# A change to a kernel

A Trainium2 kernel in Tile. Each change is traced through the code before it is run; then its result is given, and at the end why.

## The inputs

From the reference program:

~~~python
D_MODEL = 1024
BATCH = 1
SEQ = 512
DEPTH = 2
D_FF = 2816
GDN_HEADS = 8
GDN_DK = 128
GDN_DV = 128
CONV_K = 4
CHUNK = 64
MLA_HEADS = 8
Q_LORA = 384
KV_LORA = 256
QK_NOPE = 128
QK_ROPE = 64
V_HEAD = 128
ROPE_THETA = 10000.0
Q_BLOCK = 128
EPS = 1e-6
N_MOD = 9
GDN_QK = GDN_HEADS * GDN_DK
GDN_V = GDN_HEADS * GDN_DV
GDN_CONV_C = 2 * GDN_QK + GDN_V
MLA_QK = QK_NOPE + QK_ROPE
IN_SIZES = (GDN_CONV_C, GDN_V, GDN_HEADS, GDN_HEADS, Q_LORA, KV_LORA, QK_ROPE, D_MODEL, D_MODEL)
N_IN = GDN_CONV_C + GDN_V + 2 * GDN_HEADS + Q_LORA + KV_LORA + QK_ROPE + 2 * D_MODEL
kernel_name = 'hybrid_gdn_mla_macaron_adaln'
~~~

The reference program's inputs, by name, type and shape:

~~~text
x: float32 [1, 512, 1024]
c: float32 [1, 1024]
positions: int32 [1, 512]
ada_w: float32 [2, 1024, 9216]
ada_b: float32 [2, 9216]
norm_ffn1: float32 [2, 1024]
ffn1_w1: float32 [2, 1024, 2816]
ffn1_w3: float32 [2, 1024, 2816]
ffn1_w2: float32 [2, 2816, 1024]
norm_mix: float32 [2, 1024]
w_in: float32 [2, 1024, 6864]
gdn_conv: float32 [2, 4, 3072]
gdn_a_log: float32 [2, 8]
gdn_dt_bias: float32 [2, 8]
gdn_out_gain: float32 [2, 128]
mla_q_lat_gain: float32 [2, 384]
mla_kv_lat_gain: float32 [2, 256]
mla_w_q_up: float32 [2, 384, 1536]
mla_w_kv_up: float32 [2, 256, 2048]
mla_q_norm: float32 [2, 192]
mla_k_norm: float32 [2, 192]
w_branch_a: float32 [2, 1024, 1024]
w_branch_b: float32 [2, 1024, 1024]
w_out: float32 [2, 1024, 1024]
norm_ffn2: float32 [2, 1024]
ffn2_w1: float32 [2, 1024, 2816]
ffn2_w3: float32 [2, 1024, 2816]
ffn2_w2: float32 [2, 2816, 1024]
~~~

## The kernel

This version passes the check below. Parts that the changes do not touch are left out, as marked.

~~~python
import math
from contextlib import ExitStack
import concourse.bass as bass
import concourse.tile as tile
from concourse import mybir
from concourse._compat import with_exitstack
F32 = mybir.dt.float32
F32R = mybir.dt.float32r
I32 = mybir.dt.int32
AF = mybir.ActivationFunctionType
ALU = mybir.AluOpType
AX = mybir.AxisListType
P = 128
SEQ = 512
D = 1024
KT = D // P
NT = SEQ // P
DEPTH = 2
DFF = 2816
FT = DFF // P
THIRDS = ((0, 8), (8, 16), (16, 22))
HEADS = 8
NI = HEADS * NT
QL = 3
KL = 2
NOPE = 128
ROPE = 64
QK = NOPE + ROPE
PAIRS = HEADS // 2
EPS = 1e-6
NEG = -1e30
HALVES = ((0, 256), (256, 512))
FULL = ((0, 512),)
FILL_INVERT = (12, 12, 12, 12, 12, 12, 12, 8, 8, 8)
FILL_DELTA = ((0, 2, 2), (2, 2, 2), (2, 2, 2), (2, 2, 2))
FILL_ATTEND = (0, 0, 0, 0, 0, 5, 5, 5)
FILL_ATTEND_LAST = (2,) * 8
NORM_AT = (1, 3)
BEGIN = "kkkwwwwwwkwkkkk"
BEGIN_PE = (1, 2)
WQ, WK, WV, WZ, WLAT, WMISC, WGA, WGB = 0, 8, 16, 24, 32, 37, 38, 46
N_WIN = 54
V_NORM, V_ADAB, V_CONV, V_OG, V_QLG, V_KVG, V_QN, V_KN, V_ALOG, V_DTB, V_QPE, V_KPE = (
    0, 24, 96, 192, 193, 196, 198, 199, 200, 208, 216, 280)
N_VEC = 344
C_ID, C_NEG, C_NEGT, C_INVF = 0, 128, 256, 384
N_CONST = 416
BUFS = {
    "raw": 2, "wlo": 3, "whi": 3, "hhi": 1, "hlo": 1, "A": 2, "O": 8, "M": 1, "L": 5, "c3": 5, "cv": 3, "g": 7,
    "s1": 6, "vec": 2, "mod": 2, "nr": 4, "nv": 4, "sc4": 2, "ssq": 2, "sso": 2, "som": 2, "mx": 4, "smx": 4,
    "ss": 2, "scl": 2, "rk": 2, "acc": 3, "sm": 2, "sc": 2, "po": 1,
}
ALIGN = {"hhi": 2048, "hlo": 2048, "A": 2048, "L": 512, "O": 256, "whi": 256, "wlo": 256}
class Trunk:
    def __init__(self, ctx, tc, aps):
        self.tc = tc
        self.nc = tc.nc
        self.ap = aps
        self.sb = ctx.enter_context(tc.tile_pool(name="sb", bufs=1))
        self.ps = ctx.enter_context(tc.tile_pool(name="ps", bufs=1, space=bass.MemoryType.PSUM))
        self.count = 0
        self.pin = False
        self.units, self.body, self.ahead = [], None, None
        self.queue = []
    def order(self, i):
        return self.tc.keep_in_program_order(i)
    def mm(self, *a, **k):
        i = self.nc.tensor.matmul(*a, **k)
        if self.pin:
            self.tc.keep_in_program_order(i)
    def tr(self, *a, **k):
        i = self.nc.tensor.transpose(*a, **k)
        if self.pin:
            self.tc.keep_in_program_order(i)
    def t(self, tag, shape, dt=F32):
        self.count += 1
        return self.sb.tile(list(shape), dt, tag=tag, name=f"{tag}_{self.count}", bufs=BUFS.get(tag, 1),
                            align_bytes=ALIGN.get(tag))
    def p(self, tag, shape=(P, SEQ)):
        self.count += 1
        return self.ps.tile(list(shape), F32, tag=tag, name=f"{tag}_{self.count}", bufs=BUFS[tag])
    def slab(self, src, n, place=None):
        nc = self.nc
        raw = self.t("raw", [P, 1024])
        hi, lo = place or (self.t("whi", [P, 1024], F32R), self.t("wlo", [P, 1024], F32R))
        nc.sync.dma_start(raw[:, :n], src)
        for a in range(0, n, 512):
            s = slice(a, min(a + 512, n))
            nc.scalar.copy(hi[:, s], raw[:, s])
            nc.vector.tensor_sub(lo[:, s], raw[:, s], hi[:, s].bitcast(F32))
        return hi, lo
    def mm3(self, out, w, x, start, stop):
        nc = self.nc
        self.mm(out, w[0], x[0], start=start, stop=False)
        self.mm(out, w[0], x[1], start=False, stop=False)
        self.mm(out, w[1], x[0], start=False, stop=stop)
    def split(self, hi, lo, src, scale=None):
        nc = self.nc
        if scale is None:
            nc.scalar.copy(hi, src)
            nc.vector.tensor_sub(lo, src, hi.bitcast(F32))
        else:
            nc.scalar.activation(hi, src, AF.Identity, scale=scale)
            nc.vector.scalar_tensor_tensor(lo, src, scale, hi.bitcast(F32), ALU.mult, ALU.subtract)
    def proj(self, out, w, acts, cols=(0, 512), ks=None):
        a, b = cols
        n = len(acts)
        for k in range(n) if ks is None else ks:
            xh, xl = acts[k]
            ws = slice(k * P, (k + 1) * P)
            self.mm3(out[:, a:b], (w[0][:, ws], w[1][:, ws]), (xh[:, a:b], xl[:, a:b]), k == 0, k == n - 1)
    def proj_steps(self, out, w, acts):
        for k in range(len(acts)):
            self.proj(out, w, acts, ks=(k,))
            yield
    def run_unit(self, unit):
        load, body = unit
        for _ in body(load()):
            pass
    def fill(self, n):
        for _ in range(n):
            while True:
                if self.body is None:
                    if not self.units:
                        return
                    load, body = self.units.pop(0)
                    self.body = body(self.ahead or load())
                    self.ahead = self.units[0][0]() if self.units else None
                if next(self.body, 0) != 0:
                    break
                self.body = None
    def fill_all(self):
        while self.units or self.body:
            self.fill(1)
    def hacts(self):
        return [(self.hhi[:, k, :], self.hlo[:, k, :]) for k in range(KT)]
    def setup(self):
        nc = self.nc
        self.one = self.t("ones", [P, 1])
        nc.vector.memset(self.one, 1.0)
        self.ones = self.one[:].to_broadcast([P, P])
        self.x = self.t("M", [P, KT, SEQ])
        self.condb = self.t("condb", [P, D])
        for k in range(0, KT, 2):
            nc.sync.dma_start(self.x[:, k:k + 2, :], self.ap["x"][:, k:k + 2, :])
        ct = self.t("ct", [P, KT])
        nc.sync.dma_start(ct, self.ap["c"])
        nc.sync.dma_start(self.condb, self.ap["crow"].to_broadcast([P, D]))
        self.cond = self.t("cond", [P, KT])
        self.const = self.t("const", [P, N_CONST])
        self.ident = self.const[:, C_ID:C_ID + P]
        self.neg = self.const[:, C_NEG:C_NEG + P]
        self.negt = self.const[:, C_NEGT:C_NEGT + P]
        nc.sync.dma_start(self.ident, self.ap["consts"][:, C_ID:C_ID + P])
        return ct
    def setup_late(self):
        nc = self.nc
        nc.sync.dma_start(self.const[:, P:], self.ap["consts"][:, P:])
        upper = self.t("s1", [P, P])
        nc.sync.dma_start(upper, self.ap["upper"])
        self.upper = self.t("upper", [P, P], F32R)
        nc.vector.tensor_copy(self.upper, upper)
    def rope_tables(self):
        nc = self.nc
        half = ROPE // 2
        n = NT * half
        pi_ = self.t("pos_i", [P, NT], I32)
        pos = self.t("pos", [P, NT])
        nc.sync.dma_start(pi_, self.ap["positions"])
        self.order(nc.vector.tensor_copy(pos, pi_))
        ang = self.t("s1", [P, n])
        for i in range(NT):
            nc.vector.tensor_scalar(ang[:, i * half:(i + 1) * half], self.const[:, C_INVF:C_INVF + half],
                                    pos[:, i:i + 1], None, ALU.mult)
        magic = 1.5 * 2.0 ** 23
        k = self.t("s1", [P, n])
        nc.vector.tensor_scalar(k, ang, 1.0 / (2.0 * math.pi), magic, ALU.mult, ALU.add)
        nc.vector.tensor_scalar(k, k, magic, None, ALU.subtract)
        r = self.t("s1", [P, n])
        two_pi = 2.0 * math.pi
        c1 = 6.28125
        c2 = 1.93500518798828125e-3
        c3 = two_pi - c1 - c2
        nc.vector.scalar_tensor_tensor(r, k, -c1, ang, ALU.mult, ALU.add)
        nc.vector.scalar_tensor_tensor(r, k, -c2, r, ALU.mult, ALU.add)
# ... lines 186 to 195 left out
    def layer_vectors(self, l):
        nc = self.nc
        vec = self.t("vec", [P, N_VEC])
        nc.sync.dma_start(vec, self.ap["vec"][l])
        mod = self.t("mod", [P, 72])
        return vec, mod
    def ada_block(self, l, j, i, mod):
        raw = self.t("L", [P, D])
        self.nc.sync.dma_start(raw, self.ap["ada_w"][l, j, i])
        o = j * KT + i
        self.order(self.nc.vector.scalar_tensor_tensor(raw, raw, 1.0, self.condb, ALU.mult, ALU.mult,
                                                       accum_out=mod[:, o:o + 1]))
    def ada_block_pe(self, i, out):
        raw = self.t("L", [P, KT, P])
        self.nc.sync.dma_start(raw, self.ap["ada_s"][i])
        for k in range(KT):
            self.mm(out, raw[:, k, :], self.cond[:, k:k + 1], start=k == 0, stop=k == KT - 1)
    def ada_chunk(self, l, j, vec, mod):
        def step(i):
            self.ada_block(l, j, i, mod)
            if i == KT - 1:
                o = j * KT
                self.nc.vector.tensor_add(mod[:, o:o + KT], mod[:, o:o + KT], vec[:, V_ADAB + o:V_ADAB + o + KT])
        return [lambda i=i: step(i) for i in range(KT)]
    def tick(self, n=1):
        for _ in range(n):
            if self.queue:
                self.queue.pop(0)()
    def drain(self):
        while self.queue:
            self.queue.pop(0)()
    def set_gain(self, j, vec, mod):
        gain = self.t(f"gain{j}", [P, KT])
        o = (3 * j + 1) * KT
        self.nc.vector.scalar_tensor_tensor(gain, mod[:, o:o + KT], 1.0,
                                            vec[:, V_NORM + j * KT:V_NORM + (j + 1) * KT], ALU.add, ALU.mult)
        return gain
    def set_gate(self, j, mod):
        gate = self.t(f"gate{j}", [P, KT])
        self.nc.vector.tensor_scalar(gate, mod[:, (3 * j + 2) * KT:(3 * j + 3) * KT], 0.5, 0.5, ALU.mult, ALU.add)
        return gate
    def norm_square(self, k, cols):
        nc = self.nc
        a, b = cols
        if k == 0:
            if a == 0:
                self.ss = self.t("g", [P, SEQ])
            nc.scalar.activation(self.ss[:, a:b], self.x[:, k, a:b], AF.Square)
        else:
            sq = self.t("g", [P, SEQ])
            nc.scalar.activation(sq[:, a:b], self.x[:, k, a:b], AF.Square)
            nc.vector.tensor_add(self.ss[:, a:b], self.ss[:, a:b], sq[:, a:b])
    def rsqrt(self, out, a, table=True):
        nc = self.nc
        n = out.shape[-1]
# ... lines 251 to 256 left out
        for _ in range(1 if table else 3):
# ... lines 258 to 260 left out
    def norm_scale(self, cols):
# ... lines 262 to 264 left out
        ps = self.p("sm", [P, n, P])
# ... lines 266 to 274 left out
        yield rb[:].rearrange("p t c -> p (t c)")
    def norm(self, j, gain, mod, cols):
        scale = self.norm_scale(cols)
        for _ in range(2):
            self.pin = cols[0] == 0
            rb = next(scale)
            self.pin = False
            if rb is None:
                yield
        self.norm_apply(j, gain, mod, cols, rb)
    def norm_apply(self, j, gain, mod, cols, rb):
        nc = self.nc
        a, b = cols
# ... lines 288 to 301 left out
    def residual(self, m, ps, gate, cols):
        a, b = cols
        self.nc.vector.scalar_tensor_tensor(self.x[:, m, a:b], ps[:, a:b], gate[:, m:m + 1], self.x[:, m, a:b],
                                            ALU.mult, ALU.add)
# ... lines 306 to 333 left out
    def ffn_early(self, l, w):
        return [self.slab(self.ap[f"{w}_{n}"][l, m].rearrange("p k c -> p (k c)"), 1024)
                for n, m in (("w1", 0), ("w3", 0), ("w1", 1))]
# ... lines 337 to 341 left out
        def up_slab(src, m):
            return self.slab(src[l, m].rearrange("p k c -> p (k c)"), 1024)
# ... lines 344 to 358 left out
        def up(m):
            s1 = up_slab(w1, m)
            s3 = up_slab(w3, m)
            ps1, ps3 = self.p("acc"), self.p("sc")
            self.proj(ps1, s1, acts)
            self.proj(ps3, s3, acts)
            glu(m, ps1, ps3)
            if m > 2:
                self.tick(2)
# ... lines 368 to 380 left out
        def first_begun():
            n = len(early) // 2
            s = up_slab(w3, n)
            for m in range(n):
                glu(m, early[2 * m], early[2 * m + 1])
            ps = self.p("sc")
            self.proj(ps, s, acts)
            glu(n, early[2 * n], ps)
            return n + 1
        def down(i):
            k0, k1 = THIRDS[i]
            xs = [g[k] for k in range(k0, k1)]
            get = lambda m, place=None: self.slab(w2[l, m, :, k0:k1, :].rearrange("p k c -> p (k c)"), (k1 - k0) * P,
                                                  place)
            spare = []
            if i == 2:
                for _ in range(2):
                    sp = self.t("A", [P, 4, 1024], F32R)
                    spare += [(sp[:, 0], sp[:, 1]), (sp[:, 2], sp[:, 3])]
            self.close(get, xs, gate, finish if i == 2 else None, spare, ahead if i == 2 else None)
# ... lines 401 to 409 left out
    def conv(self, ps, vec, tile_index, out):
        nc = self.nc
        w = [vec[:, V_CONV + 4 * tile_index + j:V_CONV + 4 * tile_index + j + 1] for j in range(4)]
        acc = self.t("cv", [P, SEQ])
        nc.scalar.activation(acc, ps, AF.Identity, scale=w[3])
        for j in range(3):
            s = 3 - j
            nc.vector.scalar_tensor_tensor(acc[:, s:], ps[:, :SEQ - s], w[j], acc[:, s:], ALU.mult, ALU.add)
        th = self.t("cv", [P, SEQ])
        nc.scalar.activation(th, acc, AF.Tanh, scale=0.5)
        nc.vector.scalar_tensor_tensor(out, th, 1.0, acc, ALU.add, ALU.mult)
    def token_major(self, src):
        ps = self.p("sm", [P, NT, P])
        for c in range(NT):
            self.tr(ps[:, c, :], src[:, c * P:(c + 1) * P], self.ident)
        return ps
    def sum_squares(self, src, out):
        nc = self.nc
        sq = self.t("g", [P, NT, P])
        nc.scalar.activation(sq, src, AF.Square)
        nc.vector.tensor_reduce(out, sq, axis=AX.X, op=ALU.add)
    def win(self, l, m):
        return self.slab(self.ap["w_in"][l, m].rearrange("p k c -> p (k c)"), 1024)
    def gates(self, misc, vec):
# ... lines 434 to 441 left out
        nc.scalar.activation(S3(th), hc(ROPE), AF.Tanh, scale=0.5)
# ... lines 443 to 447 left out
        nc.scalar.activation(u, u, AF.Exp, scale=-1.0)
# ... lines 449 to 466 left out
        ps = self.p("sm", [P, 2, NI])
# ... lines 468 to 472 left out
        G = t("G")
# ... lines 474 to 480 left out
    def cum_rows(self, gt, h):
        ps = self.p("sm", [P, NT, P])
        for c in range(NT):
            i = h * NT + c
            for part in ("ghi", "glo"):
                self.mm(ps[:, c, :], gt[part][:, i:i + 1].to_broadcast([P, P]), self.upper,
                                      start=part == "ghi", stop=part == "glo")
        return ps
    def decay(self, gt, h, rows):
        nc = self.nc
        hs = slice(h * NT, (h + 1) * NT)
        e = self.t("g", [P, NT, P])
        nc.vector.tensor_sub(e, rows, gt["G"][:, hs].unsqueeze(2).to_broadcast([P, NT, P]))
        nc.gpsimd.tensor_add(e, e, self.neg.unsqueeze(1).to_broadcast([P, NT, P]))
        nc.scalar.activation(e, e, AF.Exp)
        nc.gpsimd.tensor_mul(e, e, gt["kap"][:, hs].unsqueeze(2).to_broadcast([P, NT, P]))
        return e
# ... lines 498 to 512 left out
    def invert(self, mall, tt):
        nc = self.nc
        B = 32
# ... lines 516 to 540 left out
        QUADS = [(slice(16 * i, 16 * i + 16), 16 * i, slice(a * B, (a + 1) * B), slice((a + 1) * B, (a + 2) * B), i, a)
# ... lines 542 to 590 left out
        def qv(i, w):
            if i == 0:
                st["qv"] = self.t("O", [P, 2, SEQ])
            ps = self.p("acc")
            yield from self.proj_steps(ps, w, acts)
            self.conv(ps, vec, (h, 16 + h)[i], st["qv"][:, i, :])
        def z(w):
            ps = self.p("acc")
            yield from self.proj_steps(ps, w, acts)
            zt = self.t("cv", [P, SEQ])
            nc.scalar.activation(zt, ps, AF.Tanh, scale=0.5)
            st["z2"] = self.t("c3", [P, SEQ])
            nc.vector.scalar_tensor_tensor(st["z2"], zt, 1.0, ps, ALU.add, ALU.mult)
# ... lines 604 to 625 left out
        st.update(qT=qT, e=e, kd=kd, vn=vn, osb=self.t("g", [P, NT, P]), state=None)
# ... lines 627 to 668 left out
    def gdn_tail(self, st):
        nc = self.nc
        ssq, osb, z2 = st["ssq"], st["osb"], st["z2"]
        a, m = st["sso"], self.t("som", [P, NT])
        nc.vector.tensor_scalar(ssq, ssq, 4.0 * EPS, EPS * P, ALU.add, ALU.mult)
        nc.vector.scalar_tensor_tensor(a, a, 1.0 / P, ssq, ALU.mult, ALU.add)
        self.rsqrt(m[:], a[:])
        nc.vector.tensor_mul(osb, osb, m[:].unsqueeze(2).to_broadcast([P, NT, P]))
        yield
        ot = self.p("po")
        for c in range(NT):
            self.tr(ot[:, c * P:(c + 1) * P], osb[:, c, :], self.ident)
        nc.vector.scalar_tensor_tensor(z2, ot, self.ogh, z2, ALU.mult, ALU.mult)
        o = self.t("O", [P, 2, SEQ], F32R)
        self.split(o[:, 0, :], o[:, 1, :], z2)
        st["o"] = (o[:, 0, :], o[:, 1, :])
    def latent_units(self, l, vec, ms, out):
# ... lines 686 to 688 left out
        def unit(i, w):
            ps = self.p("acc")
            yield from self.proj_steps(ps, w, acts)
            s2 = self.t("cv", [P, SEQ])
            nc.scalar.activation(s2, ps, AF.Square)
            if i in (0, QL):
                keep["sq"] = s2
            else:
                nc.vector.tensor_add(keep["sq"], keep["sq"], s2)
            la = self.t("L", [P, 2, SEQ], F32R)
            gcol = V_QLG + i
            self.split(la[:, 0, :], la[:, 1, :], ps, vec[:, gcol:gcol + 1])
            out.append((la[:, 0, :], la[:, 1, :]))
            if i in (QL - 1, QL + KL - 1):
                s = self.p("sm", [P, NT, P])
                for c in range(NT):
                    self.mm(s[:, c, :], keep["sq"][:, c * P:(c + 1) * P], self.ones, start=True, stop=True)
                which = 0 if i < QL else 1
                n = (QL, KL)[which] * P
                nc.vector.tensor_scalar(ms[:, which, :], s[:, :, 0], 1.0 / n, EPS, ALU.mult, ALU.add)
        return [(lambda i=i: self.win(l, WLAT + i), lambda w, i=i: unit(i, w)) for i in range(QL + KL)]
    def rope(self, out, x, a, b, heads):
        nc = self.nc
        half = ROPE // 2
        ab = lambda t, lo, n: t[:, lo:lo + n].unsqueeze(1).to_broadcast([P, heads, n])
        sw = self.t("s1", [P, heads, ROPE])
        nc.gpsimd.tensor_mul(out, x, ab(a, 0, ROPE))
        nc.gpsimd.tensor_mul(sw[:, :, 0:half], x[:, :, half:ROPE], ab(b, 0, half))
        nc.gpsimd.tensor_mul(sw[:, :, half:ROPE], x[:, :, 0:half], ab(b, half, half))
        nc.gpsimd.tensor_add(out, out, sw)
    def rope_gains(self, vec, col, tag):
        nc = self.nc
        half = ROPE // 2
        ab = self.t(tag, [P, 2, NT, ROPE])
        a, b = ab[:, 0], ab[:, 1]
        g1 = vec[:, col:col + half].unsqueeze(1).to_broadcast([P, NT, half])
        g2 = vec[:, col + half:col + ROPE].unsqueeze(1).to_broadcast([P, NT, half])
        nc.gpsimd.tensor_mul(a[:, :, 0:half], self.cos, g1)
        nc.gpsimd.tensor_mul(a[:, :, half:], self.cos, g2)
        nc.gpsimd.tensor_mul(b[:, :, 0:half], self.sin, g2)
        nc.gpsimd.tensor_scalar(b[:, :, 0:half], b[:, :, 0:half], -1.0, None, ALU.mult)
        nc.gpsimd.tensor_mul(b[:, :, half:], self.sin, g1)
        return a, b
    def mla_keys_pe(self, misc, vec):
        nc = self.nc
        ka, kb = self.rope_gains(vec, V_KPE, "g")
        kr = self.t("kr", [P, NT, ROPE])
        sspe = self.t("sspe", [P, NT])
        sq = self.t("g", [P, NT, ROPE])
        nc.scalar.activation(sq, misc[:, :, 0:ROPE], AF.Square)
        nc.vector.tensor_reduce(sspe, sq, axis=AX.X, op=ALU.add)
        half = ROPE // 2
        sw = self.t("g", [P, NT, ROPE])
        nc.gpsimd.tensor_mul(kr, misc[:, :, 0:ROPE], ka)
        nc.gpsimd.tensor_mul(sw[:, :, 0:half], misc[:, :, half:ROPE], kb[:, :, 0:half])
        nc.gpsimd.tensor_mul(sw[:, :, half:], misc[:, :, 0:half], kb[:, :, half:])
        nc.gpsimd.tensor_add(kr, kr, sw)
        return kr, sspe
    def mla_make(self, l, pr, lat, mla, st):
        nc = self.nc
        ql, kl = lat[:QL], lat[QL:]
        A = self.t("A", [P, KT, SEQ])
        V = A[:, 6:8, :].rearrange("p a b -> p (a b)").rearrange("p (t c) -> p t c", t=NT)
        wq_ap, wkv_ap = self.ap["w_q_up"], self.ap["w_kv_up"]
        wqs = [self.slab(wq_ap[l, pr, :, 0:2, :].rearrange("p k c -> p (k c)"), 4 * QK),
               self.slab(wq_ap[l, pr, :, 2:3, :].rearrange("p k c -> p (k c)"), 2 * QK)]
        wkv = self.slab(wkv_ap[l, pr].rearrange("p k c -> p (k c)"), 1024)
        ss = self.t("ss", [P, 2, NT, 2])
        kraw = [self.t("c3", [P, 2, 2, P]) for _ in range(2)]
        def query_tail(t, qtm, qr):
            ts_ = slice(t * P, (t + 1) * P)
            tp = self.p("sm", [P, 3, P])
            for i in range(2):
                self.tr(tp[:, i, :], qtm[:, i, 0:NOPE], self.ident)
            self.tr(tp[:, 2, :], qr[:].rearrange("p h d -> p (h d)"), self.ident)
            nc.scalar.activation(A[:, 0:2, ts_], tp[:, 0:2, :], AF.Identity, scale=mla["gqk"])
            nc.vector.tensor_copy(A[:, 2, ts_], tp[:, 2, :])
        tail = None
        for t in range(NT):
            ts_ = slice(t * P, (t + 1) * P)
            ps = self.p("acc", [P, 2, QK])
            p2 = ps[:].rearrange("p h d -> p (h d)")
            for k in range(QL):
                whi, wlo = wqs[k // 2]
                cs = slice((k % 2) * 2 * QK, (k % 2 + 1) * 2 * QK)
                self.mm3(p2, (ql[k][0][:, ts_], ql[k][1][:, ts_]), (whi[:, cs], wlo[:, cs]), k == 0, k == QL - 1)
            qtm = self.t("cv", [P, 2, QK])
            nc.scalar.copy(qtm, ps)
            nc.scalar.activation(ps, ps, AF.Square)
            nc.vector.tensor_reduce(ss[:, 0, t, :], ps, axis=AX.X, op=ALU.add)
            qr = self.t("s1", [P, 2, ROPE])
            self.rope(qr, qtm[:, :, NOPE:QK], mla["qa"][:, t, :], mla["qb"][:, t, :], 2)
            if tail is not None:
                query_tail(*tail)
            tail = (t, qtm, qr)
            pk = self.p("acc")
            for k in range(KL):
                cs = slice(k * 512, (k + 1) * 512)
                self.mm3(pk, (kl[k][0][:, ts_], kl[k][1][:, ts_]), (wkv[0][:, cs], wkv[1][:, cs]), k == 0, k == KL - 1)
            kn = pk[:, 0:256].rearrange("p (h d) -> p h d", h=2)
            nc.vector.tensor_scalar(V[:, t, :], pk[:, 256:512], mla["rkv"][:, t:t + 1], None, ALU.mult)
            nc.scalar.copy(kraw[t // 2][:, t % 2], kn)
            nc.scalar.activation(kn, kn, AF.Square)
            nc.vector.tensor_reduce(ss[:, 1, t, :], kn, axis=AX.X, op=ALU.add)
            yield
        query_tail(*tail)
        b2 = lambda col: col.unsqueeze(2).to_broadcast([P, NT, 2])
        nc.vector.tensor_scalar(ss[:, 0], ss[:, 0], 1.0 / QK, None, ALU.mult)
        nc.vector.tensor_add(ss[:, 0], ss[:, 0], b2(mla["qms"][:]))
        nc.vector.tensor_mul(ss[:, 1], ss[:, 1], b2(mla["rkv2"][:]))
        nc.vector.tensor_add(ss[:, 1], ss[:, 1], b2(mla["kpe"][:]))
        scl = self.t("scl", [P, 2, NT, 2])
        self.rsqrt(scl[:].rearrange("p a t h -> p (a t h)"), ss[:].rearrange("p a t h -> p (a t h)"))
        nc.vector.tensor_scalar(scl[:, 0], scl[:, 0], QK ** -0.5, None, ALU.mult)
        rk = self.t("rk", [P, NT, 2])
        nc.vector.tensor_mul(rk, scl[:, 1], b2(mla["rkv"][:]))
        for t in range(NT):
            ts_ = slice(t * P, (t + 1) * P)
            kr = kraw[t // 2][:, t % 2]
            nc.vector.tensor_mul(kr, kr, rk[:, t, :].unsqueeze(2).to_broadcast([P, 2, P]))
            kp = self.t("s1", [P, 2, ROPE])
            nc.vector.tensor_mul(kp, mla["kr"][:, t, :].unsqueeze(1).to_broadcast([P, 2, ROPE]),
                                 scl[:, 1, t, :].unsqueeze(2).to_broadcast([P, 2, ROPE]))
            tp = self.p("sm", [P, 3, P])
            for i in range(2):
                self.tr(tp[:, i, :], kr[:, i, :], self.ident)
            self.tr(tp[:, 2, :], kp[:].rearrange("p h d -> p (h d)"), self.ident)
            nc.vector.tensor_copy(A[:, 3:6, ts_], tp)
        st.update(A=A, V=V, scl=scl)
    def attend(self, st, hh, i, out_tag, outs):
        nc = self.nc
        A, V, scl = st["A"], st["V"], st["scl"]
        pe = slice(64 * hh, 64 * hh + 64)
        n = (i + 1) * P
        qs = slice(i * P, n)
        ps = self.p("sc")
        self.mm(ps[:, :n], A[:, hh, qs], A[:, 3 + hh, :n], start=True, stop=False)
        self.mm(ps[:, :n], A[pe, 2, qs], A[pe, 5, :n], start=False, stop=True)
        nc.vector.tensor_add(ps[:, qs], ps[:, qs], self.negt)
        mx = self.t("mx", [P, 1])
        nc.vector.tensor_reduce(mx, ps[:, :n], axis=AX.X, op=ALU.max)
        sc = scl[:, 0, i, hh:hh + 1]
        nc.vector.tensor_scalar(mx, mx, sc, -1.0, ALU.mult, ALU.mult)
        pr = self.t("g", [P, SEQ])
        sm = self.t("smx", [P, 1])
        nc.scalar.activation(pr[:, :n], ps[:, :n], AF.Exp, bias=mx, scale=sc, accum_out=sm)
        nc.vector.reciprocal(sm, sm)
        nc.vector.tensor_scalar(pr[:, :n], pr[:, :n], sm, None, ALU.mult)
        yield
        pt = self.p("sm")
        for k in range(i + 1):
            ks = slice(k * P, (k + 1) * P)
            self.tr(pt[:, ks], pr[:, ks], self.ident)
        pT = self.t("g", [P, SEQ])
        nc.scalar.copy(pT[:, :n], pt[:, :n])
        yield
        if i == 0:
            st["po"] = self.p("po")
        po = st["po"]
        for k in range(i + 1):
            self.mm(po[:, qs], V[:, k, hh * P:(hh + 1) * P], pT[:, k * P:(k + 1) * P],
                             start=k == 0, stop=k == i)
        if i == NT - 1:
            o = self.t(out_tag, [P, 2, SEQ], F32R)
            self.split(o[:, 0, :], o[:, 1, :], po)
            outs.append((o[:, 0, :], o[:, 1, :]))
    def mix_early(self, l):
        return [self.win(l, WMISC), self.win(l, WK), self.win(l, WK + 1)]
    def mix(self, l, vec, gate, finish, ws, ahead):
        nc = self.nc
        xs = self.ap["spill"]
        for k in range(KT):
            nc.sync.dma_start(xs[:, k, :], self.x[:, k, :])
        acts = self.hacts()
        kt = self.t("A", [P, HEADS, SEQ])
# ... lines 864 to 885 left out
        heads = [{} for _ in range(HEADS)]
# ... lines 887 to 895 left out
        kr, sspe = self.mla_keys_pe(misc, vec)
# ... lines 897 to 906 left out
        for i, _ in enumerate(self.invert(mall, tt)):
            self.fill(FILL_INVERT[i])
        t1 = []
        def ga_unit(m, w):
            if m == 0:
                t1.append(self.t("M", [P, KT, SEQ]))
            ps = self.p("acc")
            yield from self.proj_steps(ps, w, acts)
            nc.scalar.activation(t1[0][:, m, :], ps, AF.Tanh, scale=0.5)
        gas = [(lambda m=m: self.win(l, WGA + m), lambda w, m=m: ga_unit(m, w)) for m in range(KT)]
        self.units += gas + lat_units[3:]
        for _ in self.gdn_prep(l, 0, gt, kT[0], heads[0]):
            pass
        tail = iter(())
        for h in range(HEADS):
            prep = self.gdn_prep(l, h + 1, gt, kT[h + 1], heads[h + 1]) if h + 1 < HEADS else iter(())
            for c in range(NT):
                for i, _ in enumerate(self.gdn_chunk(h, c, gt, kT[h], tt, heads[h])):
                    if c == 1 and i == 2:
                        next(tail, None)
                    if c > 0 and i == 0:
                        next(prep, None)
                    self.fill(FILL_DELTA[c][i])
            tail = self.gdn_tail(heads[h])
            next(tail)
        self.fill(2)
        next(tail, None)
        self.fill_all()
        ga = [st["o"] for st in heads]
        qa, qb = self.rope_gains(vec, V_QPE, "c3")
        rkv, rkv2, kpe, qms, gqk = (self.t(n, [P, w]) for n, w in
                                    (("rkv", NT), ("rkv2", NT), ("kpe", NT), ("qms", NT), ("gqk", 1)))
# ... lines 939 to 942 left out
        nc.vector.tensor_scalar(qms, ms[:, 0, :], EPS, None, ALU.mult)
        nc.vector.tensor_mul(gqk, vec[:, V_QN:V_QN + 1], vec[:, V_KN:V_KN + 1])
        mla = dict(rkv=rkv, rkv2=rkv2, kpe=kpe, qms=qms, gqk=gqk, kr=kr, qa=qa, qb=qb)
        def a_unit(m, w):
            ps = self.p("acc")
            yield from self.proj_steps(ps, w, ga)
            nc.vector.scalar_tensor_tensor(t1[0][:, m, :], t1[0][:, m, :], 1.0, ps, ALU.add, ALU.mult)
        later = [(lambda m=m: self.slab(self.ap["w_branch_a"][l, m].rearrange("p k c -> p (k c)"), 1024),
                  lambda w, m=m: a_unit(m, w)) for m in range(KT)]
        gb = {}
        def gb_unit(m, w):
            if m % 2 == 0:
                gb["t"] = self.t("O", [P, 2, SEQ])
            ps = self.p("acc")
            yield from self.proj_steps(ps, w, acts)
            gb[m] = gb["t"][:, m % 2, :]
            nc.scalar.activation(gb[m], ps, AF.Tanh, scale=0.5)
        gbs = [(lambda m=m: self.win(l, WGB + m), lambda w, m=m: gb_unit(m, w)) for m in range(KT)]
        pairs = [{} for _ in range(PAIRS)]
        ob = []
        for _ in self.mla_make(l, 0, lat, mla, pairs[0]):
            pass
        for u in later:
            self.run_unit(u)
        wait = []
        for pr in range(PAIRS):
            last = pr + 1 == PAIRS
            make = iter(()) if last else self.mla_make(l, pr + 1, lat, mla, pairs[pr + 1])
            for step in range(2 * NT):
                cur = self.attend(pairs[pr], step // NT, step % NT, "O" if pr < 2 else "L", ob)
                next(cur)
                wait.append(cur)
                if step < 5:
                    next(make, None)
                elif step == 5 and not last:
                    self.units += gbs[2 * pr:2 * pr + 2]
                if last and step == 0:
                    self.units += gbs[6:]
                if len(wait) > 1:
                    next(wait[-2])
                if len(wait) > 2:
                    self.fill((FILL_ATTEND_LAST if last else FILL_ATTEND)[step])
                    next(wait.pop(0), None)
            if not last:
                self.fill_all()
        next(wait[-1])
        self.fill_all()
        for cur in wait:
            next(cur, None)
        yh = self.t("A", [P, KT, SEQ], F32R)
        yl = self.t("A", [P, KT, SEQ], F32R)
        for m in range(KT):
            w = self.slab(self.ap["w_branch_b"][l, m].rearrange("p k c -> p (k c)"), 1024)
            ps = self.p("acc")
            self.proj(ps, w, ob)
            y = self.t("g", [P, SEQ])
            nc.vector.scalar_tensor_tensor(y, gb[m], 1.0, ps, ALU.add, ALU.mult)
            nc.gpsimd.tensor_add(y, y, t1[0][:, m, :])
            self.split(yh[:, m, :], yl[:, m, :], y)
        ys = [(yh[:, k, :], yl[:, k, :]) for k in range(KT)]
        self.x = self.t("M", [P, KT, SEQ])
        for k in range(KT):
            nc.sync.dma_start(self.x[:, k, :], xs[:, k, :])
        spare = [tuple(self.t("O", [P, 1024], F32R) for _ in range(2)) for _ in range(4)]
        self.close(lambda m, place=None: self.slab(self.ap["w_out"][l, m].rearrange("p k c -> p (k c)"), 1024, place),
                   ys, gate, finish, spare, ahead)
    def begin(self, ct, vec, mod):
        nc, ordered = self.nc, self.order
        w1, w3 = self.ap["ffn1_w1"], self.ap["ffn1_w3"]
        self.pin = True
        ss = self.t("g", [P, SEQ])
        for k in range(KT):
            sq = self.t("g", [P, SEQ]) if k else ss
            ordered(nc.scalar.activation(sq, self.x[:, k, :], AF.Square))
            if k:
                ordered(nc.vector.tensor_add(ss, ss, sq))
        ps = self.p("sm", [P, NT, P])
        for i in range(NT):
            self.mm(ps[:, i, 0:1], ss[:, i * P:(i + 1) * P], self.one, start=True, stop=True)
        ordered(nc.scalar.activation(self.cond, ct, AF.Silu))
        ordered(nc.scalar.activation(self.condb, self.condb, AF.Silu))
        var, rn, t = (self.t(n, [P, NT]) for n in ("nv", "nv", "nr"))
        ordered(nc.vector.tensor_scalar(var, ps[:, :, 0], 1.0 / D, EPS, ALU.mult, ALU.add))
        ordered(nc.scalar.activation(rn, var, AF.Sqrt))
        ordered(nc.vector.reciprocal(rn, rn))
        ordered(nc.vector.scalar_tensor_tensor(t, rn, -0.5, rn, ALU.mult, ALU.mult))
        ordered(nc.vector.tensor_mul(t, t, var))
        ordered(nc.vector.scalar_tensor_tensor(rn, t, 1.5, rn, ALU.add, ALU.mult))
        rp = self.p("po", [P, NT, P])
        for i in range(NT):
            self.mm(rp[:, i, :], rn[:, i:i + 1].to_broadcast([P, P]), self.ident, start=True, stop=True)
        rb = self.t("c3", [P, SEQ])
        ordered(nc.scalar.copy(rb, rp[:].rearrange("p t c -> p (t c)")))
        shp = self.p("po", [P, KT])
        self.hhi = self.t("hhi", [P, KT, SEQ], F32R)
        self.hlo = self.t("hlo", [P, KT, SEQ], F32R)
        acts = self.hacts()
        gain = self.t("gain0", [P, KT])
# ... lines 1041 to 1047 left out
        def low():
            if late:
                k, h, sh = late.pop()
                ordered(nc.vector.scalar_tensor_tensor(acts[k][1], h, sh, acts[k][0].bitcast(F32), ALU.add,
                                                       ALU.subtract))
                ks.append(k)
                for s, p in zip(slabs, prods):
                    self.proj(p, s, acts, ks=(k,))
        k = 0
        for what in BEGIN:
            if what == "w":
                low()
                n = len(slabs)
                raw = raws[:, n - 2] if 2 <= n < 6 else self.t("raw", [P, 1024])
                hi, lo = spare[n] or (self.t("whi", [P, 1024], F32R), self.t("wlo", [P, 1024], F32R))
                nc.sync.dma_start(raw, (w1, w3)[n % 2][0, n // 2].rearrange("p k c -> p (k c)"))
                for a in (0, 512):
                    s = slice(a, a + 512)
                    ordered(nc.scalar.copy(hi[:, s], raw[:, s]))
                    ordered(nc.vector.tensor_sub(lo[:, s], raw[:, s], hi[:, s].bitcast(F32)))
# ... lines 1068 to 1081 left out
            ordered(nc.vector.scalar_tensor_tensor(h, self.x[:, k, :], gain[:, k:k + 1], rb, ALU.mult, ALU.mult))
            ordered(nc.vector.tensor_add(sh, shp[:, k:k + 1] if k in BEGIN_PE else sh,
                                         vec[:, V_ADAB + k:V_ADAB + k + 1]))
            ordered(nc.scalar.activation(acts[k][0], h, AF.Identity, bias=sh))
            late.append((k, h, sh))
            k += 1
        low()
        self.pin = False
        return prods
    def run(self, out):
        nc = self.nc
        ct = self.setup()
        vec, mod = self.layer_vectors(0)
        early = self.begin(ct, vec, mod)
        self.setup_late()
        nxt = {}
        def then(make, *a):
            def ahead():
                nxt["w"] = make(*a)
            return ahead
        for l in range(DEPTH):
            state = {}
            def done(j, v, md):
                def finish(m, cols):
                    self.norm_square(m, cols)
                    if m < KT - 1:
                        return None
                    if cols[0] == 0:
                        state[j] = self.set_gain(j, v, md)
                    return self.norm(j, state[j], md, cols)
                return finish
            for j in range(2, 8):
                self.queue += self.ada_chunk(l, j, vec, mod)
            if l == 0:
                self.queue.append(self.rope_tables)
            g1 = {}
            self.ffn(l, "ffn1", _Lazy(lambda: self.set_gate(0, mod)), done(1, vec, mod),
                     early if l == 0 else nxt["w"], then(self.mix_early, l))
            self.drain()
            self.mix(l, vec, self.set_gate(1, mod), done(2, vec, mod), nxt["w"], then(self.ffn_early, l, "ffn2"))
            self.queue += self.ada_chunk(l, 8, vec, mod)
            if l + 1 < DEPTH:
                nvec, nmod = self.layer_vectors(l + 1)
                self.queue += self.ada_chunk(l + 1, 1, nvec, nmod) + self.ada_chunk(l + 1, 0, nvec, nmod)
                self.ffn(l, "ffn2", _Lazy(lambda: self.set_gate(2, mod)), done(0, nvec, nmod), nxt["w"],
                         then(self.ffn_early, l + 1, "ffn1"))
                vec, mod = nvec, nmod
            else:
                def emit(m, cols):
                    a, b = cols
                    nc.sync.dma_start(out[:, m, a:b], self.x[:, m, a:b])
                self.ffn(l, "ffn2", _Lazy(lambda: self.set_gate(2, mod)), emit, nxt["w"])
class _Lazy:
    def __init__(self, make):
        self.make = make
        self.tile = None
    def __getitem__(self, key):
        if self.tile is None:
            self.tile = self.make()
        return self.tile[key]
@with_exitstack
def trunk_kernel(ctx: ExitStack, tc: tile.TileContext, aps: dict, out: bass.AP):
    Trunk(ctx, tc, aps).run(out)
def layout(inp):
    import numpy as np
    f = {k: np.asarray(v) for k, v in inp.items()}
    L = DEPTH
    A = np.ascontiguousarray
    f32 = np.float32
    def mtiles(w):
        K, M = w.shape[1:]
        return A(w.reshape(L, K // P, P, M // P, P).transpose(0, 3, 2, 1, 4))
    def cols(v):
        return v.reshape(L, -1, P).transpose(0, 2, 1)
    def rows(v):
        return np.broadcast_to(v[:, None, :], (L, P, v.shape[1]))
    out = {}
    out["x"] = A(f["x"][0].T.reshape(KT, P, SEQ).transpose(1, 0, 2))
    out["positions"] = A(f["positions"][0].reshape(NT, P).T)
    out["c"] = A(f["c"][0].reshape(KT, P).T)
    out["ada_s"] = A(f["ada_w"][0, :, :D].reshape(KT, P, KT, P).transpose(2, 1, 0, 3)[list(BEGIN_PE)])
    out["crow"] = A(f["c"][:1])
    out["ada_w"] = A(f["ada_w"].reshape(L, D, 9, KT, P).transpose(0, 2, 3, 4, 1))
    for n in ("ffn1", "ffn2"):
        for w in ("w1", "w3", "w2"):
            out[f"{n}_{w}"] = mtiles(f[f"{n}_{w}"])
    w = f["w_in"]
    o = np.cumsum([0, 3072, 1024, 8, 8, 384, 256, 64, 1024, 1024])
    qkv, z, b, a, ql, kl, pe, ga, gb = (w[:, :, o[i]:o[i + 1]] for i in range(9))
    pad = np.zeros((L, D, P - ROPE - 2 * HEADS), w.dtype)
    out["w_in"] = mtiles(np.concatenate([qkv, z, ql, kl, pe, b, a, pad, ga, gb], axis=2))
    wq = f["mla_w_q_up"].reshape(L, QL, P, PAIRS, 2 * QK)
    out["w_q_up"] = A(wq.transpose(0, 3, 2, 1, 4))
    wk = f["mla_w_kv_up"].reshape(L, KL, P, PAIRS, 2, 2, P)
    out["w_kv_up"] = A(wk.transpose(0, 3, 2, 1, 5, 4, 6).reshape(L, PAIRS, P, KL, 512))
    for n in ("w_branch_a", "w_branch_b", "w_out"):
        out[n] = mtiles(f[n])
    conv = f["gdn_conv"].reshape(L, 4, 24, P).transpose(0, 3, 2, 1).reshape(L, P, 96)
    qn, kn = f["mla_q_norm"], f["mla_k_norm"]
    out["vec"] = A(np.concatenate([
        cols(f["norm_ffn1"]), cols(f["norm_mix"]), cols(f["norm_ffn2"]), cols(f["ada_b"]), conv,
        cols(f["gdn_out_gain"]), cols(f["mla_q_lat_gain"]), cols(f["mla_kv_lat_gain"]),
        cols(qn[:, :NOPE]), cols(kn[:, :NOPE]), rows(f["gdn_a_log"]), rows(f["gdn_dt_bias"]),
        rows(qn[:, NOPE:]), rows(kn[:, NOPE:])], axis=2))
    upper = np.triu(np.ones((P, P), f32))
    neg = np.where(upper > 0, f32(0), f32(NEG)).astype(f32)
    half = ROPE // 2
    invf = np.power(10000.0, (-np.arange(half, dtype=f32) / half).astype(np.float64)).astype(f32)
    out["upper"] = upper
    out["consts"] = A(np.concatenate(
        [np.eye(P, dtype=f32), neg, neg.T, np.broadcast_to(invf, (P, half))], axis=1))
    return out
def kernel(**inputs):
    import concourse.bacc as bacc
    from concourse.bass_utils import run_bass_kernel_spmd
    nc = bacc.Bacc("TRN2", target_bir_lowering=False, num_devices=1, dynamic_dma_scratch_size=4096)
    arrays, aps = {}, {}
    for name, a in layout(inputs).items():
        arrays[f"in_{name}"] = a
        aps[name] = nc.dram_tensor(f"in_{name}", a.shape, mybir.dt.from_np(a.dtype), kind="ExternalInput").ap()
    aps["spill_e"] = nc.dram_tensor("spill_e", (DEPTH, HEADS, P, NT, P), F32, kind="Internal").ap()
    aps["spill"] = nc.dram_tensor("spill", (P, KT, SEQ), F32, kind="Internal").ap()
    out = nc.dram_tensor("out_xT", (P, KT, SEQ), F32, kind="ExternalOutput").ap()
    with tile.TileContext(nc) as tc:
        trunk_kernel(tc, aps, out)
    r = run_bass_kernel_spmd(nc, [arrays], core_ids=[0])
    got = r.results[0]["out_xT"]
    return got.transpose(2, 1, 0).reshape(1, SEQ, D).copy()
~~~

## The check

Each version is built for the chip and then run in the instruction-level simulator with its race detector on. The run must end, and the outputs must be finite and agree with the reference within bounds. A version can fail by a data race, a semaphore race, a deadlock, NaN or inf, wrong values, a read of memory that it has not written, or a refusal by the build. The simulator fills memory that was never written with NaN and refuses most reads of bytes that still belong to an earlier tile. Tile gives a tile its slot at its first write; tiles of one tag take their slots in the order in which the code first writes them, while other ready work may be reordered; a deadlock over slots is found when the kernel is built.

## Change 1, to the kernel above

~~~diff
--- before.py
+++ after.py
@@ -50,7 +50,7 @@
     "s1": 6, "vec": 2, "mod": 2, "nr": 4, "nv": 4, "sc4": 2, "ssq": 2, "sso": 2, "som": 2, "mx": 4, "smx": 4,
     "ss": 2, "scl": 2, "rk": 2, "acc": 3, "sm": 2, "sc": 2, "po": 1,
 }
-ALIGN = {"hhi": 2048, "hlo": 2048, "A": 2048, "L": 512, "O": 256, "whi": 256, "wlo": 256}
+ALIGN = {"hhi": 2048, "hlo": 2048, "A": 2048, "kpe2": 256, "L": 512, "O": 256, "whi": 256, "wlo": 256}
 class Trunk:
     def __init__(self, ctx, tc, aps):
         self.tc = tc
@@ -140,7 +140,7 @@
         nc.vector.memset(self.one, 1.0)
         self.ones = self.one[:].to_broadcast([P, P])
         self.x = self.t("M", [P, KT, SEQ])
-        self.condb = self.t("condb", [P, D])
+        self.condb = self.t("L", [P, D])
         for k in range(0, KT, 2):
             nc.sync.dma_start(self.x[:, k:k + 2, :], self.ap["x"][:, k:k + 2, :])
         ct = self.t("ct", [P, KT])
@@ -748,6 +748,14 @@
         nc = self.nc
         ql, kl = lat[:QL], lat[QL:]
         A = self.t("A", [P, KT, SEQ])
+        qp = A[:, 2:4, :].bitcast(F32R)
+        if pr % 2:
+            kp2 = [self.t("O", [P, 2, SEQ], F32R) for _ in range(2)]
+            kph, kpl = kp2[0][:], kp2[1][:]
+        else:
+            kp2 = self.t("kpe2", [P, 4, SEQ], F32R)
+            kph, kpl = kp2[:, 0:2, :], kp2[:, 2:4, :]
+        twice = lambda x: x.unsqueeze(1).to_broadcast([P, 2, ROPE])
         V = A[:, 6:8, :].rearrange("p a b -> p (a b)").rearrange("p (t c) -> p t c", t=NT)
         wq_ap, wkv_ap = self.ap["w_q_up"], self.ap["w_kv_up"]
         wqs = [self.slab(wq_ap[l, pr, :, 0:2, :].rearrange("p k c -> p (k c)"), 4 * QK),
@@ -757,12 +765,14 @@
         kraw = [self.t("c3", [P, 2, 2, P]) for _ in range(2)]
         def query_tail(t, qtm, qr):
             ts_ = slice(t * P, (t + 1) * P)
-            tp = self.p("sm", [P, 3, P])
+            tp = self.p("sm", [P, 4, P])
             for i in range(2):
                 self.tr(tp[:, i, :], qtm[:, i, 0:NOPE], self.ident)
-            self.tr(tp[:, 2, :], qr[:].rearrange("p h d -> p (h d)"), self.ident)
+            for i in range(2):
+                self.tr(tp[:, 2 + i, :], twice(qr[:, i, :]), self.ident)
             nc.scalar.activation(A[:, 0:2, ts_], tp[:, 0:2, :], AF.Identity, scale=mla["gqk"])
-            nc.vector.tensor_copy(A[:, 2, ts_], tp[:, 2, :])
+            nc.scalar.copy(qp[:, :, ts_], tp[:, 2:4, :])
+            nc.vector.tensor_sub(qp[ROPE:, :, ts_], tp[ROPE:, 2:4, :], qp[ROPE:, :, ts_].bitcast(F32))
         tail = None
         for t in range(NT):
             ts_ = slice(t * P, (t + 1) * P)
@@ -809,21 +819,23 @@
             kp = self.t("s1", [P, 2, ROPE])
             nc.vector.tensor_mul(kp, mla["kr"][:, t, :].unsqueeze(1).to_broadcast([P, 2, ROPE]),
                                  scl[:, 1, t, :].unsqueeze(2).to_broadcast([P, 2, ROPE]))
-            tp = self.p("sm", [P, 3, P])
+            tp = self.p("sm", [P, 4, P])
             for i in range(2):
                 self.tr(tp[:, i, :], kr[:, i, :], self.ident)
-            self.tr(tp[:, 2, :], kp[:].rearrange("p h d -> p (h d)"), self.ident)
-            nc.vector.tensor_copy(A[:, 3:6, ts_], tp)
-        st.update(A=A, V=V, scl=scl)
+            for i in range(2):
+                self.tr(tp[:, 2 + i, :], twice(kp[:, i, :]), self.ident)
+            nc.vector.tensor_copy(A[:, 4:6, ts_], tp[:, 0:2, :])
+            self.split(kph[:, :, ts_], kpl[:, :, ts_], tp[:, 2:4, :])
+        st.update(A=A, V=V, scl=scl, qp=qp, kph=kph, kpl=kpl)
     def attend(self, st, hh, i, out_tag, outs):
         nc = self.nc
         A, V, scl = st["A"], st["V"], st["scl"]
-        pe = slice(64 * hh, 64 * hh + 64)
         n = (i + 1) * P
         qs = slice(i * P, n)
         ps = self.p("sc")
-        self.mm(ps[:, :n], A[:, hh, qs], A[:, 3 + hh, :n], start=True, stop=False)
-        self.mm(ps[:, :n], A[pe, 2, qs], A[pe, 5, :n], start=False, stop=True)
+        self.mm(ps[:, :n], A[:, hh, qs], A[:, 4 + hh, :n], start=True, stop=False)
+        self.mm(ps[:, :n], st["qp"][:, hh, qs], st["kph"][:, hh, :n], start=False, stop=False)
+        self.mm(ps[:, :n], st["qp"][:, hh, qs], st["kpl"][:, hh, :n], start=False, stop=True)
         nc.vector.tensor_add(ps[:, qs], ps[:, qs], self.negt)
         mx = self.t("mx", [P, 1])
         nc.vector.tensor_reduce(mx, ps[:, :n], axis=AX.X, op=ALU.max)
@@ -949,14 +961,12 @@
             nc.vector.scalar_tensor_tensor(t1[0][:, m, :], t1[0][:, m, :], 1.0, ps, ALU.add, ALU.mult)
         later = [(lambda m=m: self.slab(self.ap["w_branch_a"][l, m].rearrange("p k c -> p (k c)"), 1024),
                   lambda w, m=m: a_unit(m, w)) for m in range(KT)]
-        gb = {}
         def gb_unit(m, w):
-            if m % 2 == 0:
-                gb["t"] = self.t("O", [P, 2, SEQ])
             ps = self.p("acc")
             yield from self.proj_steps(ps, w, acts)
-            gb[m] = gb["t"][:, m % 2, :]
-            nc.scalar.activation(gb[m], ps, AF.Tanh, scale=0.5)
+            gate_b = self.t("g", [P, SEQ])
+            nc.scalar.activation(gate_b, ps, AF.Tanh, scale=0.5)
+            nc.scalar.dma_start(self.ap["spill_b"][l, m], gate_b)
         gbs = [(lambda m=m: self.win(l, WGB + m), lambda w, m=m: gb_unit(m, w)) for m in range(KT)]
         pairs = [{} for _ in range(PAIRS)]
         ob = []
@@ -993,10 +1003,12 @@
         yl = self.t("A", [P, KT, SEQ], F32R)
         for m in range(KT):
             w = self.slab(self.ap["w_branch_b"][l, m].rearrange("p k c -> p (k c)"), 1024)
+            gate_b = self.t("c3", [P, SEQ])
+            nc.sync.dma_start(gate_b, self.ap["spill_b"][l, m])
             ps = self.p("acc")
             self.proj(ps, w, ob)
             y = self.t("g", [P, SEQ])
-            nc.vector.scalar_tensor_tensor(y, gb[m], 1.0, ps, ALU.add, ALU.mult)
+            nc.vector.scalar_tensor_tensor(y, gate_b, 1.0, ps, ALU.add, ALU.mult)
             nc.gpsimd.tensor_add(y, y, t1[0][:, m, :])
             self.split(yh[:, m, :], yl[:, m, :], y)
         ys = [(yh[:, k, :], yl[:, k, :]) for k in range(KT)]
@@ -1021,6 +1033,7 @@
             self.mm(ps[:, i, 0:1], ss[:, i * P:(i + 1) * P], self.one, start=True, stop=True)
         ordered(nc.scalar.activation(self.cond, ct, AF.Silu))
         ordered(nc.scalar.activation(self.condb, self.condb, AF.Silu))
+        nc.scalar.dma_start(self.ap["spill_c"], self.condb)
         var, rn, t = (self.t(n, [P, NT]) for n in ("nv", "nv", "nr"))
         ordered(nc.vector.tensor_scalar(var, ps[:, :, 0], 1.0 / D, EPS, ALU.mult, ALU.add))
         ordered(nc.scalar.activation(rn, var, AF.Sqrt))
@@ -1119,6 +1132,8 @@
                      early if l == 0 else nxt["w"], then(self.mix_early, l))
             self.drain()
             self.mix(l, vec, self.set_gate(1, mod), done(2, vec, mod), nxt["w"], then(self.ffn_early, l, "ffn2"))
+            self.condb = self.t("L", [P, D])
+            nc.sync.dma_start(self.condb, self.ap["spill_c"])
             self.queue += self.ada_chunk(l, 8, vec, mod)
             if l + 1 < DEPTH:
                 nvec, nmod = self.layer_vectors(l + 1)
@@ -1194,12 +1209,14 @@
 def kernel(**inputs):
     import concourse.bacc as bacc
     from concourse.bass_utils import run_bass_kernel_spmd
-    nc = bacc.Bacc("TRN2", target_bir_lowering=False, num_devices=1, dynamic_dma_scratch_size=4096)
+    nc = bacc.Bacc("TRN2", target_bir_lowering=False, num_devices=1, dynamic_dma_scratch_size=512)
     arrays, aps = {}, {}
     for name, a in layout(inputs).items():
         arrays[f"in_{name}"] = a
         aps[name] = nc.dram_tensor(f"in_{name}", a.shape, mybir.dt.from_np(a.dtype), kind="ExternalInput").ap()
     aps["spill_e"] = nc.dram_tensor("spill_e", (DEPTH, HEADS, P, NT, P), F32, kind="Internal").ap()
+    aps["spill_b"] = nc.dram_tensor("spill_b", (DEPTH, KT, P, SEQ), F32, kind="Internal").ap()
+    aps["spill_c"] = nc.dram_tensor("spill_c", (P, D), F32, kind="Internal").ap()
     aps["spill"] = nc.dram_tensor("spill", (P, KT, SEQ), F32, kind="Internal").ap()
     out = nc.dram_tensor("out_xT", (P, KT, SEQ), F32, kind="ExternalOutput").ap()
     with tile.TileContext(nc) as tc:
~~~

### Trace

**Step 1, the hunks.**
- `ALIGN` gains `"kpe2": 256`. `BUFS` has no `kpe2`, so `BUFS.get(tag, 1)` gives it one slot.
- `condb` moves from its own tag to tag `L` (5 slots).
- `mla_make`: `qp` is an F32R view of `A[:, 2:4]`. `kph`/`kpl` live in `kpe2` for even `pr` and in two `O` tiles for odd `pr`.
- `query_tail`: `tp` grows to `[P, 4, P]`, both rope halves are transposed doubled, and `qp` gets high and low parts.
- Key loop: same doubling; nope keys move to `A[:, 4:6]`; `split` writes `kph`/`kpl`.
- `attend`: one F32 matmul and two F32R matmuls in one group.
- `gb_unit`: the gate goes through a `g` tile to `spill_b`.
- Branch b: the gate returns in a `c3` tile.
- `begin`: `condb` is stored to `spill_c`.
- `run`: after each `mix`, `condb` is a new `L` tile loaded from `spill_c`.
- DMA scratch goes from 4096 to 512; two DRAM tensors are added.

**Step 2, space.** `kpe2` is 4·512·4 = 8192 bytes per partition. The old `condb` tag gives back 1024·4 = 4096 and the scratch 4096−512 = 3584. Net growth is 512 bytes plus any alignment gap. Other tags keep their maximum: `L` 4096, `O` 4096, `c3` 2048, `g` 2048. The complete total depends on tiles in omitted parts (gates, invert, gdn_prep), so it cannot be formed. Every printed DMA is issued from sync or scalar, and the Trainium skill's DMA page places only the gpsimd descriptor rings in an SBUF carveout. No printed line needs the scratch that was cut. Space leaves a small residual risk.

**Step 3, does `condb` in `L` starve the ada blocks?** Setup's DMA first-writes it, taking one of five slots. `ada_block` writes `raw` and consumes it at once by an ordered vector instruction, so four remaining slots suffice. `ada_block_pe` likewise consumes its `raw` immediately, through `self.cond`. Part of `begin` is left out, but the two helpers that draw from `L` are printed. In layer 0, chunks 2..7 are the last users, and `self.drain()` emits them all before `mix`. The five `la` tiles of `mix` therefore follow the last read of `condb` in code order.

After `mix`, the new `condb` needs an `L` slot. The four attention outputs in `L` were read by `self.proj(ps, w, ob)` before `self.close`. That `condb` serves chunk 8, next-layer chunks 1 and 0, and layer 1's 2..7. Layer 1's `drain()` ends its use before layer 1's latents. No cycle appears.

**Step 4, are the contents of `spill_c` right?** The in-place SiLU precedes `nc.scalar.dma_start(self.ap["spill_c"], self.condb)` in program order on the same tile, so Tile gives the DMA a wait on that activation. The reload is a read of the same DRAM tensor, and Tile tracks read-after-write through access history and makes the semaphores. The reload is not squared through SiLU a second time: the activation stands only in `begin`.

**Step 5, the `O` slots.** Before the pair loop, eight head outputs fill `O`. Pair 0 runs `mla_make` before `later` has released them, but `pr = 0` uses `kpe2`. Then all `a_unit`s run and free the eight. Pair 1's `kph`/`kpl` are first written on the fifth `next(make)`, at step 4 of pair 0. Outputs of pairs 0 and 1 take four slots, pair 1's keys two, pair 3's keys two: eight at most, with the former four gate tiles gone. The eight `spare` tiles come after every score and every `ob` projection. That closes the slot count.

**Step 6, the one `kpe2` slot.** Pair 2 first writes it at step 4 of pair 1. Pair 0's last score matmuls are in the first segment of `attend`, emitted by `next(cur)` at step 7 of pair 0. The leftovers in `wait` only transpose and multiply by `V`. The old tile's release precedes the new write.

**Step 7, slices of `A`.** Queries use 0:2, `qp` 2:4, nope keys 4:6, `V` 6:8: disjoint and within `KT = 8`. `attend` reads `A[:, hh]` and `A[:, 4 + hh]`, `hh` in 0..1, so indices 4 and 5. All four token blocks of `qp` are written: `query_tail` runs for t = 0..2 inside the loop and t = 3 after it. Key blocks t = 0..3 are written before `st.update`, which is reached on the fifth call.

**Step 8, the arithmetic.** `twice` gives 128 columns, the same 64 values twice, so after transposing rows 0..63 and 64..127 are equal. `scalar.copy` puts the rounded query in all rows; the `tensor_sub` replaces rows 64..127 with the residue. With `kph` the 128-row contraction gives qhi·khi + qlo·khi; with `kpl` it gives qhi·klo + qlo·klo. The sum is the full product for head `hh`. Keys and queries of the other head do not mix, since index `hh` selects them.

**Step 9, legality.** The `tensor_sub` has one PSUM input and one SBUF input, output at partition 64, all on the same start partition; the in-place overlap is exact. `tp` is 4·128·4 = 2048 bytes, one bank. Scores are at most 512 columns. Only the first matmul has `start=True`, so the later two accumulate, as the Trainium skill's PSUM page describes for `first_mm`. The F32R operands are written under F32R: `qp` by the copy and subtraction, `kph`/`kpl` by `split`. Is a `[P, 2, 64]` input with step 0 a legal transpose source? Dim 0 remains the partition and later dims are element steps, which the skill's SBUF page allows, and `to_broadcast` operands feed matmuls elsewhere. Whether the builder insists on a two-dimensional shape there, or objects to a tile holding both F32 and F32R slices, no printed line shows; some doubt remains.

**Step 10, gate through DRAM.** Units 0..5 are queued by pairs 0..2 and units 6..7 by `gbs[6:]`; `fill_all` finishes all before branch b. Each `[l, m]` block is 128×512 and written once before its read. `g`: alive at once are about a newest `pr`, two `pT` and a gate or two, below 7. `c3`: `qa/qb` one plus two pairs' `kraw` is five; the reloads follow the last of them. The `acc` bank is released once the Tanh has read it.

**Step 11, weighing.** No certain fault was found. Residual risks are the build's acceptance of the broadcast transpose source and the 512-byte growth. The riskiest new access is the odd pairs' keys in `O`, closed by `for u in later: self.run_unit(u)` standing before the pair loop and by the gate tiles having left that tag. The forecast is a pass.

Verdict before the run: it passes the check (chance of passing: 71 in 100).

### Result

The version was refused by the build.

~~~text
AssertionError: matmul: the stationary operand (lhsT) lowers to [[128, 128], [0, 2], [1, 64]], which must be a [K, M] pattern with exactly one free dimension (got 3 dims including the partition dim); slice or rearrange lhsT so its free dims merge (the compiler back end: "RHS AP can only have one free dimension")
  line 973, in mix: for _ in self.mla_make(l, 0, lat, mla, pairs[0]):
  line 792, in mla_make: query_tail(*tail)
  line 772, in query_tail: self.tr(tp[:, 2 + i, :], twice(qr[:, i, :]), self.ident)
  line 72, in tr: i = self.nc.tensor.transpose(*a, **k)
~~~

## Trying a fix

The message refuses the stationary operand of a transpose: `[[128, 128], [0, 2], [1, 64]]`, 128 partitions and then two free dimensions, 2 copies at step 0 and 64 elements at step 1. Step 9 left this shape in doubt. `twice` inserts the zero step by `to_broadcast([P, 2, ROPE])`, and the change's `self.tr(..., twice(qr[:, i, :]), ...)` hands it over unmaterialized. Steps 0 and 1 cannot merge into one 128-element dimension. The key loop's `twice(kp[:, i, :])` has the same slip. A repair has to supply 128 stored columns per head. Ordinary `s1` tiles of `[P, 2, ROPE]` do so without enlarging that tag: a vector copy doubles each query head, and each key product is written doubled. Vector inputs may keep the broadcast.

~~~diff
--- before.py
+++ after.py
@@ -770,5 +770,7 @@
                 self.tr(tp[:, i, :], qtm[:, i, 0:NOPE], self.ident)
             for i in range(2):
-                self.tr(tp[:, 2 + i, :], twice(qr[:, i, :]), self.ident)
+                qd = self.t("s1", [P, 2, ROPE])
+                nc.vector.tensor_copy(qd, twice(qr[:, i, :]))
+                self.tr(tp[:, 2 + i, :], qd[:].rearrange("p h d -> p (h d)"), self.ident)
             nc.scalar.activation(A[:, 0:2, ts_], tp[:, 0:2, :], AF.Identity, scale=mla["gqk"])
             nc.scalar.copy(qp[:, :, ts_], tp[:, 2:4, :])
@@ -817,12 +819,11 @@
             kr = kraw[t // 2][:, t % 2]
             nc.vector.tensor_mul(kr, kr, rk[:, t, :].unsqueeze(2).to_broadcast([P, 2, P]))
-            kp = self.t("s1", [P, 2, ROPE])
-            nc.vector.tensor_mul(kp, mla["kr"][:, t, :].unsqueeze(1).to_broadcast([P, 2, ROPE]),
-                                 scl[:, 1, t, :].unsqueeze(2).to_broadcast([P, 2, ROPE]))
             tp = self.p("sm", [P, 4, P])
             for i in range(2):
                 self.tr(tp[:, i, :], kr[:, i, :], self.ident)
             for i in range(2):
-                self.tr(tp[:, 2 + i, :], twice(kp[:, i, :]), self.ident)
+                kp = self.t("s1", [P, 2, ROPE])
+                nc.vector.tensor_scalar(kp, twice(mla["kr"][:, t, :]), scl[:, 1, t, i:i + 1], None, ALU.mult)
+                self.tr(tp[:, 2 + i, :], kp[:].rearrange("p h d -> p (h d)"), self.ident)
             nc.vector.tensor_copy(A[:, 4:6, ts_], tp[:, 0:2, :])
             self.split(kph[:, :, ts_], kpl[:, :, ts_], tp[:, 2:4, :])
~~~

Both transposes now read a stored 128-by-128 block whose free dimensions merge. Each `s1` tile stays at 512 bytes; at a query tail two `qr` tiles and two `qd` tiles are live, below the six slots, and the keys need two. What the refusal may have hidden is the SBUF total with its 512-byte growth, and the mixed F32 and F32R views of `A`. These leave moderate doubt, but a pass is more likely. Chance of passing: 76 in 100.

The patched version was refused by the build.

~~~text
DOES NOT COMPILE: [INTERNAL_ERROR] [NCC_INLA001] Unhandled exception with message: === BIR verification failed ===
Reason: Instruction output is consumed by FP32r matmult I-7023 but is not rounded to FP32r
Instruction: I-6538
Opcode: TensorScalarPtr
Instruction Source: (TensorScalarPtr: I-6538)Source Kernel "kernel:"File "kernel.py",line 801
Output index: 0
Argument AP:
Access Pattern: [[4096,128],[1,256]]
Offset: 3072
Memory Location: {A_1146_6484}@SB<0,122880>(128x16384)#Internal DebugInfo: <A_1146_6484||[128, 8, 512]>
[cut]
~~~

### A second try, on top of the first

The first fault is gone; a second one that it hid now shows. The backend objects that TensorScalarPtr I-6538, at line 801, writes unrounded data consumed by FP32r matmult I-7023. Its offset 3072 is 6·512 and its run 256, so it is the `V[:, t, :]` write in `A_1146_6484`. The F32R scores read only `A[:, 2:4]`, through `qp`; the refusal therefore goes by the allocation, not by the slice. The change's bitcast of `A` set it off. The message is cut after the memory location. A repair can give `qp` a tile written only as F32R. `O` matches its 4096 bytes. Pair 0, however, would meet eight head outputs there, so `later`, which reads none of pair 0's results, must release them first.

~~~diff
--- before.py
+++ after.py
@@ -749,5 +749,5 @@
         ql, kl = lat[:QL], lat[QL:]
         A = self.t("A", [P, KT, SEQ])
-        qp = A[:, 2:4, :].bitcast(F32R)
+        qp = self.t("O", [P, 2, SEQ], F32R)
         if pr % 2:
             kp2 = [self.t("O", [P, 2, SEQ], F32R) for _ in range(2)]
@@ -972,8 +972,8 @@
         pairs = [{} for _ in range(PAIRS)]
         ob = []
+        for u in later:
+            self.run_unit(u)
         for _ in self.mla_make(l, 0, lat, mla, pairs[0]):
             pass
-        for u in later:
-            self.run_unit(u)
         wait = []
         for pr in range(PAIRS):
~~~

Copy, subtraction and `split` are now the only writers behind the F32R score operands, and all write F32R. No tag grows. The `O` peak comes at pair 2's step 4: four outputs, pair 2's `qp`, and pair 3's `qp` and two key tiles, exactly eight; pair 1's three are released by then. The risk is that full tag, with no slot to spare, and any later check not yet reached. A pass is likelier than not. Chance of passing: 75 in 100.

The patched version passed the check.

The run confirms that both refusals are gone and that the space fits and the values agree; the patched version was not run on a chip. The patch cures the fault. It gives up `qp`'s place in `A`, leaving `A[:, 2:4]` idle, and the chance to emit pair 0's `mla_make` ahead of `later`. The move of `qp` to `O` was never run without that reordering, so its need is not proven. Nor is stored doubling shown to be the only repair of the first fault, as "has to supply 128 stored columns per head" claims: two transposes of the 64 columns, one into each half of the output partitions, were not tried.

## Why change 1 failed

The deciding rules are the builder's: outside the DoubleRow modes, a stationary operand has exactly one free dimension once its free dims have merged. The Trainium skill's TensorE page makes a transpose's data that operand, as `out = in.T @ identity`. Before the change, `rearrange` merged contiguous heads. The backend's second rule is that an arithmetic result, such as that of this `tensor_scalar`, written into an allocation that an FP32r matmul reads be rounded to FP32r, even in a disjoint slice; previously `attend` read `A` only as F32.

On a chip. The build refuses this version, so no program exists and nothing reaches a chip.

The trace in hindsight. Step 9 asked both right questions and left both as doubts. It leaned on "later dims are element steps, which the skill's SBUF page allows, and `to_broadcast` operands feed matmuls elsewhere". That SBUF passage is about how partitions are addressed; the count of free dims in a stationary operand is a separate rule, which the builder's message states.

The matmul precedents were assumed alike and not lowered. `gt[part][:, i:i + 1].to_broadcast([P, P])` has one free dim, `[0, 128]`. Every printed transpose source was likewise a slice or a merged `rearrange`; none kept two free dims that cannot merge.

Its other doubt, "a tile holding both F32 and F32R slices", was the second refusal; step 7's disjoint slices could not settle it. Step 11 kept the broadcast source but dropped this one, and ranked the keys in `O` as the riskiest access. The 512 bytes of step 2 did fit: the patched version keeps that growth and passes. Its `O` use differs from step 5's count, so the pass does not test that count as written.

To carry over. When a change gives a transpose's data or any other stationary operand outside the DoubleRow modes a new view, by `unsqueeze(...).to_broadcast` or otherwise, write out its step and count pairs and check that the free dims merge into one; a broadcast of a single column merges, a repeated block of 64 does not. When a matmul reads F32R, check every write to the tile behind it, not just those to the slice it reads.
